# A change to a kernel

A Trainium2 kernel in Tile for eight cores. Each change is traced through the code before it is run; then its result is given, and at the end why.

## The inputs

From the reference program:

~~~python
D_MODEL = 2048
BATCH = 1
SEQ = 256
DEPTH = 2
N_A_LAYERS = DEPTH // 2
N_B_LAYERS = DEPTH - N_A_LAYERS
MLA_HEADS = 16
Q_LORA = 512
KV_LORA = 512
QK_NOPE = 128
QK_ROPE = 64
QK_HEAD = QK_NOPE + QK_ROPE
V_HEAD = 128
MLA_WIDTH = MLA_HEADS * V_HEAD
A_IN_COLS = Q_LORA + KV_LORA + QK_ROPE + MLA_WIDTH
ROPE_THETA = 10000.0
Q_BLOCK = 128
DIL_GROUPS = ((128, 1), (512, 4), (2048, 16))
N_GROUPS = 3
DIL_HEADS = 16
DIL_HEAD_DIM = 128
DIL_WIDTH = DIL_HEADS * DIL_HEAD_DIM
B_Q_COLS = N_GROUPS * DIL_WIDTH
B_IN_COLS = B_Q_COLS + DIL_WIDTH
KV_SHARED_COLS = 2 * N_GROUPS * DIL_WIDTH
LOOKBACK = 128
BAND_BLK = 128
ALIBI_MAX = 8.0
EPS = 1e-6
NEG_INF = -1e30
kernel_name = "yoco_mla_dilated_alibi_hybrid"
_drawn_inputs = setup_float32
def setup_float32(seed: int = 0) -> dict:
    key = jax.random.key(0)
    ks = jax.random.split(key, 20)
    f32 = jnp.float32
    def w(k, shape, fan_in):
        return jax.random.normal(k, shape, f32) * (fan_in ** -0.5)
    def gain(k, shape):
        return 1.0 + 0.02 * jax.random.normal(k, shape, f32)
    nA, nB = N_A_LAYERS, N_B_LAYERS
    return {
        "x": jax.random.normal(ks[0], (BATCH, SEQ, D_MODEL), f32),
        "a_ln": gain(ks[1], (nA, D_MODEL)),
        "a_w_in": w(ks[2], (nA, D_MODEL, A_IN_COLS), D_MODEL),
        "a_ln_q": gain(ks[3], (nA, Q_LORA)),
        "a_w_q_up": w(ks[4], (nA, Q_LORA, MLA_HEADS * QK_HEAD), Q_LORA),
        "a_ln_kv": gain(ks[5], (nA, KV_LORA)),
        "a_w_kv_up": w(ks[6], (nA, KV_LORA, MLA_HEADS * (QK_NOPE + V_HEAD)), KV_LORA),
        "a_q_norm": gain(ks[7], (nA, QK_HEAD)),
        "a_k_norm": gain(ks[8], (nA, QK_HEAD)),
        "a_w_o": w(ks[9], (nA, MLA_WIDTH, D_MODEL), MLA_WIDTH),
        "kv_ln": gain(ks[10], (D_MODEL,)),
        "kv_w": w(ks[11], (D_MODEL, KV_SHARED_COLS), D_MODEL),
        "kv_k_norm": gain(ks[12], (N_GROUPS, DIL_HEAD_DIM)),
        "b_ln": gain(ks[13], (nB, D_MODEL)),
        "b_w_in": w(ks[14], (nB, D_MODEL, B_IN_COLS), D_MODEL),
        "b_q_norm": gain(ks[15], (nB, N_GROUPS, DIL_HEAD_DIM)),
        "b_w_o": w(ks[16], (nB, DIL_WIDTH, D_MODEL), DIL_WIDTH),
    }
def setup_float32(seed=0):
    import zlib
    import numpy as np
    out = dict(_drawn_inputs(seed))
    spreads = {}
    factors = {'a_ln': 8.0,
     'a_ln_q': 8.0,
     'a_ln_kv': 8.0,
     'a_q_norm': 8.0,
     'a_k_norm': 8.0,
     'kv_ln': 8.0,
     'kv_k_norm': 8.0,
     'b_ln': 8.0,
     'b_q_norm': 8.0}
    for name, (base, spread) in spreads.items():
        noise = np.random.default_rng([zlib.crc32(name.encode()), seed]).standard_normal(out[name].shape)
        drawn = base * np.exp(spread * noise) if base else spread * noise
        out[name] = __import__('jax').numpy.asarray(drawn.astype(out[name].dtype))
    for name, factor in factors.items():
        out[name] = (out[name] * factor).astype(out[name].dtype)
    return out
def setup_inputs():
    return {k: jnp.asarray(v).astype(jnp.bfloat16) for k, v in setup_float32(0).items()}
~~~

## The kernel

This version passes the check below.

~~~python
import math
import ml_dtypes
import numpy as np
import concourse.bass as bass
from concourse import mybir
F32 = mybir.dt.float32
F16 = mybir.dt.float16
BF = mybir.dt.bfloat16
ACT = mybir.ActivationFunctionType
ALU = mybir.AluOpType
AX = mybir.AxisListType.X
GROUPS = [list(range(8))]
EPS = 1e-6
NB = 2
KT = 16
DILS = (1, 4, 16)
NEG = -1e30
DEPTH = 4
def input_shard_spec():
    return {}
def _tables():
    p = np.arange(128)
    ident = np.eye(128, dtype=np.float32)
    half = 32
    inv = (10000.0 ** (-np.arange(half, dtype=np.float32) / half)).astype(np.float32)
    rope = []
    for b in range(NB):
        ang = (p + 128 * b).astype(np.float32)[:, None] * inv[None, :]
        c, s = np.cos(ang), np.sin(ang)
        rope += [c, c, -s, s]
    rope = np.concatenate(rope, 1).astype(np.float32)
    i = (128 + p)[:, None]
    j = np.arange(256)[None, :]
    rel = i - j
    mask_a = np.where(rel >= 0, 0.0, NEG).astype(np.float32)
    slopes = 2.0 ** (-8.0 * np.arange(1, 17, dtype=np.float32) / 16.0)
    valid = [(rel >= 0) & (rel % d == 0) & (rel // d <= 128) for d in DILS]
    bias = np.empty((8, 128, 2, 3, 256), np.float32)
    for c in range(8):
        for h in range(2):
            for g in range(3):
                bias[c, :, h, g, :] = np.where(valid[g], -slopes[2 * c + h] * rel, NEG)
    cst = np.concatenate([ident, rope, mask_a], 1).astype(np.float32)
    return ident.astype(ml_dtypes.bfloat16), cst, bias.reshape(8 * 128, 1536)
def kernel(tc, ins, outs):
    nc = tc.nc
    out = outs[0]
    V, S, T = nc.vector, nc.scalar, nc.tensor
    idb_np, cst_np, bias_np = _tables()
    idb_d = nc.inline_tensor(idb_np, name="c_identb")
    cst_d = nc.inline_tensor(cst_np, name="c_consts")
    bias_d = nc.inline_tensor(bias_np, name="c_bias")
    from contextlib import ExitStack
    with ExitStack() as es:
        wp = es.enter_context(tc.sbuf_pool(name="weights", bufs=1))
        ap = es.enter_context(tc.sbuf_pool(name="acts", bufs=1))
        sp = es.enter_context(tc.sbuf_pool(name="small", bufs=2))
        pt = es.enter_context(tc.psum_pool(name="ps_t", bufs=2))
        pm = es.enter_context(tc.psum_pool(name="ps_m", bufs=3))
        psc = es.enter_context(tc.psum_pool(name="ps_s", bufs=1))
        po = es.enter_context(tc.psum_pool(name="ps_o", bufs=1))
        pid = nc.sync.partition_id()
        pidp = nc.gpsimd.partition_id()
        es.enter_context(tc.manual_schedule(engines={mybir.EngineType.PE}))
        def A(shape, dt, name):
            return ap.tile(shape, dt, name=name)
        def W(shape, name, tag=None):
            return wp.tile(shape, BF, name=name, tag=tag or name)
        def tiny(n, name, dt=F32):
            return sp.tile([128, n], dt, name=name, tag=name)
        payc = [A([128, 258], BF, f"payc{b}") for b in range(NB)]
        evc = [A([128, 8, 258], BF, f"evc{b}") for b in range(NB)]
        payo = [A([128, 2, 128], F16, f"payo{b}") for b in range(NB)]
        evo = [A([128, 8, 256], F16, f"evo{b}") for b in range(NB)]
        payh = [A([128, 2, 128], F16, f"payh{b}") for b in range(NB)]
        evh = [A([128, 8, 256], F16, f"evh{b}") for b in range(NB)]
        pays = [A([128, 1], F32, f"pays{b}") for b in range(NB)]
        evs = [A([128, 8, 1], F32, f"evs{b}") for b in range(NB)]
        payg = [A([128, 2, 128], F16, f"payg{b}") for b in range(NB)]
        evg = [evc[b][:, :, 0:256].bitcast(F16) for b in range(NB)]
        payf = [A([128, 256], BF, f"payf{b}") for b in range(NB)]
        evf = [evo[b][:].bitcast(BF) for b in range(NB)]
        S.preload_act_table_set("natural_log_exp_and_others")
        shared = [t[:] for grp in (evc, evo, evh, evs) for t in grp]
        cc = es.enter_context(tc.collective(replica_groups=GROUPS, shared_outs=shared, sems=12))
        sem_it = iter(cc.sems)
        def gather(ev, pay):
            sem = next(sem_it)
            inc = cc.remote_dma_broadcast_einops(ev, pay, remote_sem=sem, repeat="R p f -> S p R f")
            cc.wait_inc(sem, inc, acquire=[ev])
        x_d = ins["x"][0]
        idb = A([128, 128], BF, "idb")
        nc.scalar.dma_start(out=idb[:], in_=idb_d[:, :])
        xt = ap.tile([128, NB, 2048], BF, name="xt", tag="xt")
        w_in = ins["a_w_in"][0].rearrange("(k p) c -> p k c", p=128)
        w_a = W([128, 4096], "w_a", "w_a")
        wc = w_a[:, 0:2048].rearrange("p (k c) -> p k c", k=KT)
        wkv = w_a[:, 2048:4096].rearrange("p (k c) -> p k c", k=4)
        def ldx(b, h):
            nc.sync.dma_start(out=xt[:, b, 1024 * h:1024 * h + 1024], in_=x_d[b * 128:(b + 1) * 128, 1024 * h:1024 * h + 1024])
        ldx(0, 0)
        ldx(0, 1)
        vec = A([62, 128], BF, "vec")
        row = 0
        for nm, n in (("a_ln", 16), ("kv_ln", 16), ("b_ln", 16), ("a_ln_q", 4), ("a_ln_kv", 4),
                      ("kv_k_norm", 3), ("b_q_norm", 3)):
            v_d = ins[nm]
            src = v_d[:, :] if nm == "kv_k_norm" else (v_d[0] if len(v_d.shape) > 1 else v_d[:])
            if len(src.shape) == 1:
                src = src.rearrange("(k p) -> k p", p=128)
            nc.scalar.dma_start(out=vec[row:row + n, :], in_=src)
            row += n
        for h in range(2):
            ks = slice(8 * h, 8 * h + 8)
            nc.sync.dma_start(out=wc[:, ks, :], in_=w_in[:, ks, bass.ds(pid * 128, 128)])
        cst = A([128, 640], F32, "cst")
        nc.scalar.dma_start(out=cst[:], in_=cst_d[:, :])
        gB = A([128, 2, 192], BF, "gB")
        nc.scalar.dma_start(out=gB[:, 0, :], in_=ins["a_q_norm"][0:1, :].to_broadcast([128, 192]))
        nc.scalar.dma_start(out=gB[:, 1, :], in_=ins["a_k_norm"][0:1, :].to_broadcast([128, 192]))
        ldx(1, 0)
        ldx(1, 1)
        chain = []
        def ld(dst, src):
            i = nc.sync.dma_start(out=dst, in_=src)
            if len(chain) >= DEPTH:
                tc.add_manual_dep(i.ins, chain[-DEPTH].ins.name,
                                  mybir.DependencyInfo(mybir.DependencyClass.Sync, mybir.DependencyReason.DATA))
            chain.append(i)
        wg = W([128, KT, 320], "wg", "wg")
        wkv_d = ins["a_w_kv_up"][0].rearrange("(k p) c -> p k c", p=128)
        wq_d = ins["a_w_q_up"][0].rearrange("(k p) c -> p k c", p=128)
        for h in range(4):
            ks = slice(4 * h, 4 * h + 4)
            ld(wg[:, ks, 0:64], w_in[:, ks, 1024:1088])
            ld(wg[:, ks, 64:320], w_in[:, ks, bass.ds(pid * 256 + 1088, 256)])
        for h in range(2):
            ks = slice(2 * h, 2 * h + 2)
            ld(wkv[:, ks], wkv_d[:, ks, bass.ds(pid * 512, 512)])
        wq = W([128, 4, 384], "wq")
        for h in range(2):
            ks = slice(2 * h, 2 * h + 2)
            ld(wq[:, ks], wq_d[:, ks, bass.ds(pid * 384, 384)])
        xs = A([128, NB, 256], BF, "xs")
        ld(xs[:], x_d.rearrange("(b p) c -> p b c", p=128)[:, :, bass.ds(pid * 256, 256)])
        kv_d = ins["kv_w"].rearrange("(k p) (t c) -> p k t c", p=128, t=6)
        bin_d = ins["b_w_in"][0].rearrange("(k p) (t c) -> p k t c", p=128, t=4)
        sl = bass.ds(pid * 256, 256)
        def load_b(dst, src):
            for q in range(4):
                ks = slice(4 * q, 4 * q + 4)
                ld(dst[:, ks], src[:, ks])
        wo = W([128, KT, 256], "wo", "wo")
        load_b(wo[:], ins["a_w_o"][0].rearrange("(k p) c -> p k c", p=128)[:, :, sl])
        wk = W([128, KT, 3, 256], "wk")
        wqb = W([128, KT, 3, 256], "wqb")
        for g in range(3):
            load_b(wk[:, :, g, :], kv_d[:, :, g, sl])
        for g in range(3):
            load_b(wqb[:, :, g, :], bin_d[:, :, g, sl])
        id32 = cst[:, 0:128]
        id16 = A([128, 128], F16, "id16")
        V.tensor_copy(id16[:], idb[:])
        id16q = A([128, 128], F16, "id16q")
        V.tensor_scalar(out=id16q[:], in0=idb[:], scalar1=0.25, scalar2=None, op0=ALU.mult)
        ones = A([128, 1], BF, "ones")
        V.memset(ones[:], 1.0)
        rope_c = [cst[:, 128 + 128 * b:128 + 128 * b + 64] for b in range(NB)]
        rope_s = [cst[:, 192 + 128 * b:192 + 128 * b + 64] for b in range(NB)]
        mask_a = cst[:, 384:640]
        gT = A([128, 62], F32, "gT")
        lnc = A([128, 1], F32, "lnc")
        def rsqrt(dst, src, bias=0.0):
            t = sp.tile([128, 8], F32, name="lnt", tag="lnt")
            n = src.shape[-1]
            S.activation(t[:, 0:n], src, ACT.Ln, bias=bias)
            S.activation(dst, t[:, 0:n], ACT.Exp, scale=-0.5)
        def silu_pre(gps, r, tag):
            nr = tiny(1, "nr")
            V.tensor_scalar(out=nr[:], in0=r, scalar1=-1.0, scalar2=None, op0=ALU.mult)
            e = sp.tile([128, 256], F32, name="sil_e", tag="sil_e")
            S.activation(e[:], gps, ACT.Exp, scale=nr[:])
            V.tensor_scalar(out=e[:], in0=e[:], scalar1=1.0, scalar2=1e18, op0=ALU.add, op1=ALU.min)
            S.activation(e[:], e[:], ACT.Ln)
            S.activation(e[:], e[:], ACT.Exp, scale=-1.0)
            sg = sp.tile([128, 256], F16, name="sil_g", tag="sil_g")
            V.scalar_tensor_tensor(out=sg[:], in0=gps, scalar=r, in1=e[:], op0=ALU.mult, op1=ALU.mult)
            return sg
        def silu_T(sg, dst):
            ps = pt.tile([128, 2, 128], F16, name="sil_p", tag="tp")
            for j in range(2):
                T.transpose(ps[:, j, :], sg[:, 128 * j:128 * j + 128], id16[:])
            S.copy(dst, ps[:])
        xh = ap.tile([128, KT, 256], F16, name="xh", tag="xh")
        xl = ap.tile([128, KT, 256], F16, name="xl", tag="xl")
        sgA = A([128, NB, 2, 128], F16, "sgA")
        krope = A([128, NB, 64], F32, "krope")
        khi = A([128, 3, 256], BF, "khi")
        klo = A([128, 3, 256], BF, "klo")
        vA = A([128, NB, 2, 128], F16, "vA")
        xsT = A([128, 2, 256], F32, "xsT")
        e1s, rxs, ixs, spes, rxq = [], [], [], [], []
        for b in range(NB):
            e1s.append(A([128, 1], F32, f"e1_{b}"))
            rxs.append(A([128, 1], F32, f"rx_{b}"))
            ixs.append(A([128, 1], F32, f"ix_{b}"))
            rxq.append(A([128, 1], F32, f"rxq_{b}"))
            spes.append(A([128, 1], F32, f"spe_{b}"))
        def ropef(dst, src, b, nh):
            c = rope_c[b].unsqueeze(1).to_broadcast([128, nh, 64])
            s0 = rope_s[b][:, 0:32].unsqueeze(1).to_broadcast([128, nh, 32])
            s1 = rope_s[b][:, 32:64].unsqueeze(1).to_broadcast([128, nh, 32])
            t1 = sp.tile([128, 2, 64], F32, name="rp1", tag="rp1")
            t2 = sp.tile([128, 2, 64], F32, name="rp2", tag="rp2")
            V.tensor_tensor(out=t1[:, 0:nh, :], in0=src, in1=c, op=ALU.mult)
            V.tensor_tensor(out=t2[:, 0:nh, 0:32], in0=src[:, :, 32:64], in1=s0, op=ALU.mult)
            V.tensor_tensor(out=t2[:, 0:nh, 32:64], in0=src[:, :, 0:32], in1=s1, op=ALU.mult)
            V.tensor_tensor(out=dst, in0=t1[:, 0:nh, :], in1=t2[:, 0:nh, :], op=ALU.add)
        def a_stage1(b, first=False):
            tk = slice(128 * b, 128 * b + 128)
            cps = pm.tile([128, 128], F32, name="cps", tag="mm")
            def tr(q):
                ps = pt.tile([128, 4, 128], BF, name="xps", tag="tp")
                for i in range(4):
                    k = 4 * q + i
                    T.transpose(ps[:, i, :], xt[:, b, 128 * k:128 * k + 128], idb[:])
                if first and q == 0:
                    pv = po.tile([128, 62], BF, name="pv", tag="o")
                    T.transpose(pv[:], vec[:], idb[0:62, 0:62])
                    V.tensor_copy(gT[:], pv[:])
                    nc.gpsimd.tensor_copy(lnc[:], gT[:, bass.ds(pidp + 48, 1)])
                for i in range(4):
                    k = 4 * q + i
                    S.activation(xh[:, k, tk], ps[:, i, :], ACT.Copy, scale=gT[:, k:k + 1])
                    V.scalar_tensor_tensor(out=xl[:, k, tk], in0=ps[:, i, :], scalar=gT[:, k:k + 1],
                                           in1=xh[:, k, tk], op0=ALU.mult, op1=ALU.subtract)
            def cm(q):
                for k in range(4 * q, 4 * q + 4):
                    T.matmul(cps[:], wc[:, k, :], xh[:, k, tk], start=(k == 0), stop=False)
                    T.matmul(cps[:], wc[:, k, :], xl[:, k, tk], start=False, stop=(k == KT - 1))
            tr(0)
            tr(1)
            cm(0)
            tr(2)
            cm(1)
            tr(3)
            cm(2)
            cm(3)
            sq = sp.tile([128, 128], BF, name="csq", tag="csq")
            S.activation(sq[:], cps[:], ACT.Square)
            V.tensor_scalar(out=payc[b][:, 0:128], in0=cps[:], scalar1=lnc[:], scalar2=None, op0=ALU.mult)
            V.scalar_tensor_tensor(out=payc[b][:, 128:256], in0=cps[:], scalar=lnc[:], in1=payc[b][:, 0:128],
                                   op0=ALU.mult, op1=ALU.subtract)
            ssp = po.tile([128, 1], F32, name="ssp", tag="o")
            T.matmul(ssp[:], sq[:], ones[:], start=True, stop=True)
            V.tensor_copy(payc[b][:, 256:257], ssp[:])
            V.tensor_tensor(out=payc[b][:, 257:258], in0=ssp[:], in1=payc[b][:, 256:257], op=ALU.subtract)
            gather(evc[b][:], payc[b][:])
        def x_stats(b):
            junk = sp.tile([128, 2048], BF, name="xsq", tag="xsq", bufs=1)
            ssx = tiny(1, "ssx")
            S.activation(junk[:], xt[:, b, :], ACT.Square, accum_out=ssx[:])
            V.tensor_scalar(out=ixs[b][:], in0=ssx[:], scalar1=1.0 / 2048, scalar2=EPS, op0=ALU.mult, op1=ALU.add)
            V.tensor_scalar(out=e1s[b][:], in0=ixs[b][:], scalar1=EPS, scalar2=None, op0=ALU.mult)
            rsqrt(rxs[b][:], ixs[b][:])
            V.tensor_scalar(out=rxq[b][:], in0=rxs[b][:], scalar1=192 ** -0.5, scalar2=None, op0=ALU.mult)
        gst = {}
        def a_gate(b):
            tk = slice(128 * b, 128 * b + 128)
            gps = pm.tile([128, 320], F32, name="gps", tag="mm")
            for k in range(KT):
                T.matmul(gps[:], xh[:, k, tk], wg[:, k, :], start=(k == 0), stop=False, skip_group_check=True)
                T.matmul(gps[:, 0:64], xl[:, k, tk], wg[:, k, 0:64], start=False, stop=(k == KT - 1), skip_group_check=True)
            junk2 = sp.tile([128, 64], BF, name="pesq", tag="pesq")
            S.activation(junk2[:], gps[:, 0:64], ACT.Square, scale=rxq[b][:], accum_out=spes[b][:])
            kg = sp.tile([128, 1, 64], F32, name="kg", tag="kg")
            V.scalar_tensor_tensor(out=kg[:, 0, :], in0=gps[:, 0:64], scalar=rxs[b][:], in1=gB[:, 1, 128:192], op0=ALU.mult, op1=ALU.mult)
            ropef(krope[:, b:b + 1, :], kg[:], b, 1)
            gst[b] = silu_pre(gps[:, 64:320], rxs[b][:], f"A{b}")
        def a_gate_T(b):
            tk = slice(128 * b, 128 * b + 128)
            silu_T(gst[b], sgA[:, b])
            ps = pt.tile([128, 2, 128], BF, name="xsp", tag="tp")
            for j in range(2):
                T.transpose(ps[:, j, :], xs[:, b, 128 * j:128 * j + 128], idb[:])
            V.tensor_scalar(out=xsT[:, :, tk], in0=ps[:], scalar1=1.0 / 16, scalar2=None, op0=ALU.mult)
        def softmax(scores, n):
            s = sp.tile([128, 768], F32, name="sbuf_s", tag="sbuf_s")
            (ps, scale, bia) = scores
            m = tiny(1, "mx")
            if len(ps.shape) == 3:
                dst = s[:, 0:n].rearrange("p (g k) -> p g k", g=ps.shape[1])
            else:
                dst = s[:, 0:n]
            if scale is None:
                V.tensor_tensor(out=dst, in0=ps, in1=bia, op=ALU.add)
            else:
                V.scalar_tensor_tensor(out=dst, in0=ps, scalar=scale, in1=bia, op0=ALU.mult, op1=ALU.add)
            V.tensor_reduce(out=m[:], in_=s[:, 0:n], axis=AX, op=ALU.max, negate=True)
            den = tiny(1, "den")
            P = sp.tile([128, 768], F16, name="P", tag="P")
            S.activation(P[:, 0:n], s[:, 0:n], ACT.Exp, bias=m[:], accum_out=den[:])
            dg = sp.tile([128, 128], F16, name="dg", tag="dg")
            V.reciprocal(den[:], den[:])
            V.tensor_scalar(out=dg[:], in0=id16[:], scalar1=den[:], scalar2=None, op0=ALU.mult)
            return P, dg
        def p_transpose(P, dg, n):
            PT = sp.tile([128, 768], F16, name="PT", tag="PT")
            nt = n // 128
            step = 3 if nt == 6 else 4
            for s0 in range(0, nt, step):
                s1 = min(nt, s0 + step)
                pp = pt.tile([128, 512], F32, name="ptp", tag="tp")
                for s in range(s0, s1):
                    T.matmul(pp[:, 128 * (s - s0):128 * (s - s0) + 128], P[:, 128 * s:128 * s + 128], dg[:],
                             start=True, stop=True)
                if s0 == 0:
                    V.tensor_copy(PT[:, 128 * s0:128 * s1], pp[:, 0:128 * (s1 - s0)])
                else:
                    S.copy(PT[:, 128 * s0:128 * s1], pp[:, 0:128 * (s1 - s0)])
            return PT
        def pv_mul(PT, n, vtile, sg, dst):
            nt = n // 128
            o = po.tile([128, 128], F32, name="ops", tag="o")
            for s in range(nt):
                T.matmul(o[:], vtile(s), PT[:, 128 * s:128 * s + 128], start=(s == 0), stop=(s == nt - 1))
            V.scalar_tensor_tensor(out=dst, in0=o[:], scalar=1.0 / 64, in1=sg, op0=ALU.mult, op1=ALU.mult)
        def a_stage2(b):
            nk = 128 * (b + 1)
            qps = pm.tile([128, 2, 192], F32, name="qps", tag="mm")
            kvps = pm.tile([128, 2, 256], F32, name="kvps", tag="mm")
            for i in range(4):
                for hl in range(2):
                    T.matmul(kvps[:], evc[b][:, 4 + i, 128 * hl:128 * hl + 128], wkv[:, i, :],
                             start=(i == 0 and hl == 0), stop=(i == 3 and hl == 1))
            for i in range(4):
                for hl in range(2):
                    T.matmul(qps[:], evc[b][:, i, 128 * hl:128 * hl + 128], wq[:, i, :],
                             start=(i == 0 and hl == 0), stop=(i == 3 and hl == 1))
            red = tiny(2, "red")
            V.tensor_reduce(out=red[:], in_=evc[b][:, :, 256:258].rearrange("p (t r) o -> p t r o", t=2),
                            axis=mybir.AxisListType.XY, op=ALU.add)
            it = tiny(2, "it")
            V.tensor_scalar(out=it[:], in0=red[:], scalar1=1.0 / 512, scalar2=e1s[b][:], op0=ALU.mult, op1=ALU.add)
            tq = tiny(1, "tq")
            V.tensor_scalar(out=tq[:], in0=it[:, 0:1], scalar1=192 * EPS, scalar2=None, op0=ALU.mult)
            w = tiny(1, "w")
            V.tensor_scalar(out=w[:], in0=spes[b][:], scalar1=EPS, scalar2=it[:, 1:2], op0=ALU.add, op1=ALU.mult)
            rkv = tiny(1, "rkv")
            rsqrt(rkv[:], it[:, 1:2])
            sst = tiny(4, "sst")
            jq = sp.tile([128, 192], BF, name="jq", tag="jq")
            R = tiny(8, "R")
            for j in range(2):
                S.activation(jq[:, 0:128], kvps[:, j, 0:128], ACT.Square, scale=192 ** -0.5, accum_out=sst[:, 2 + j:3 + j])
            rsqrt(R[:, 2:4], sst[:, 2:4], w[:])
            kn = sp.tile([128, 2, 128], F32, name="kn", tag="kn", bufs=1)
            kpe = sp.tile([128, 2, 64], F32, name="kpe", tag="kpe", bufs=1)
            for j in range(2):
                V.scalar_tensor_tensor(out=kn[:, j, :], in0=kvps[:, j, 0:128], scalar=R[:, 2 + j:3 + j],
                                       in1=gB[:, 1, 0:128], op0=ALU.mult, op1=ALU.mult)
            V.tensor_scalar(out=R[:, 4:6], in0=R[:, 2:4], scalar1=it[:, 1:2], scalar2=rkv[:], op0=ALU.mult, op1=ALU.mult)
            for j in range(2):
                V.tensor_scalar(out=kpe[:, j, :], in0=krope[:, b, :], scalar1=R[:, 4 + j:5 + j], scalar2=None, op0=ALU.mult)
            qhi = sp.tile([128, 3, 128], BF, name="qhi", tag="qhi", bufs=1)
            qlo = sp.tile([128, 3, 128], BF, name="qlo", tag="qlo", bufs=1)
            tk = slice(128 * b, 128 * b + 128)
            def tsplit(n0, n1, pe, hi, lo):
                ps = pt.tile([128, 3, 128], F32, name="qkp", tag="tp")
                T.transpose(ps[:, 0, :], n0, id32)
                T.transpose(ps[:, 1, :], n1, id32)
                T.transpose(ps[:, 2, :], pe[:].rearrange("p a b -> p (a b)"), id32)
                S.copy(hi, ps[:])
                V.tensor_tensor(out=lo, in0=ps[:], in1=hi, op=ALU.subtract)
            tsplit(kn[:, 0, :], kn[:, 1, :], kpe, khi[:, :, tk], klo[:, :, tk])
            qg = sp.tile([128, 2, 192], F32, name="qg", tag="qg", bufs=1)
            V.tensor_tensor(out=qg[:], in0=qps[:], in1=gB[:, 0, :].unsqueeze(1).to_broadcast([128, 2, 192]), op=ALU.mult)
            qpe = sp.tile([128, 2, 64], F32, name="qpe", tag="qpe", bufs=1)
            ropef(qpe[:], qg[:, :, 128:192], b, 2)
            tsplit(qg[:, 0, 0:128], qg[:, 1, 0:128], qpe, qhi[:], qlo[:])
            for j in range(2):
                S.activation(jq[:], qps[:, j, :], ACT.Square, accum_out=sst[:, j:j + 1])
            rsqrt(R[:, 0:2], sst[:, 0:2], tq[:])
            S.activation(vA[:, b], kvps[:, :, 128:256], ACT.Copy, scale=rkv[:])
            res = []
            for j in range(2):
                sc = psc.tile([128, 256], F32, name="scA", tag="sc")
                pairs = ((qhi, khi), (qhi, klo), (qlo, khi))
                for n, (qa, ka) in enumerate(pairs):
                    T.matmul(sc[:, 0:nk], qa[:, j, :], ka[:, j, 0:nk], start=(n == 0), stop=False)
                for n, (qa, ka) in enumerate(pairs):
                    ps_ = slice(64 * j, 64 * j + 64)
                    T.matmul(sc[:, 0:nk], qa[ps_, 2, :], ka[ps_, 2, 0:nk], start=False, stop=(n == 2))
                res.append(softmax((sc[:, 0:nk], R[:, j:j + 1], mask_a[:, 256 - nk:256]), nk))
            gst["att", b] = res
        def a_stage2b(b):
            nk = 128 * (b + 1)
            res = gst["att", b]
            PTs = [p_transpose(P, dg, nk) for P, dg in res]
            for j in range(2):
                pv_mul(PTs[j], nk, lambda q, j=j: vA[:, q, j, :], sgA[:, b, j, :], payo[b][:, j, :])
            gather(evo[b][:], payo[b][:].rearrange("p a b -> p (a b)"))
        def a_stage3(b):
            tk = slice(128 * b, 128 * b + 128)
            hp = pm.tile([128, 2, 128], F32, name="hp", tag="mm")
            for cb in range(2):
                for k in range(KT):
                    T.matmul(hp[:, cb, :], wo[:, k, 128 * cb:128 * cb + 128], evo[b][:, k // 2, 128 * (k % 2):128 * (k % 2) + 128],
                             start=(k == 0), stop=(k == KT - 1))
            V.scalar_tensor_tensor(out=payh[b][:], in0=hp[:], scalar=4.0, in1=xsT[:, :, tk], op0=ALU.mult, op1=ALU.add)
            gather(evh[b][:], payh[b][:].rearrange("p a b -> p (a b)"))
            sq = sp.tile([128, 2, 128], BF, name="hsq", tag="hsq")
            S.activation(sq[:], payh[b][:], ACT.Square)
            ssp = po.tile([128, 1], F32, name="hss", tag="o")
            for cb in range(2):
                T.matmul(ssp[:], sq[:, cb, :], ones[:], start=(cb == 0), stop=(cb == 1))
            V.tensor_copy(pays[b][:], ssp[:])
            gather(evs[b][:], pays[b][:])
        kTb = A([128, 6, 256], F16, "kTb")
        vB = A([128, NB, 3, 2, 128], F16, "vB")
        sgB = A([128, NB, 2, 128], F16, "sgB")
        class BBlock:
            def __init__(self, b):
                self.b = b
                self.tk = slice(128 * b, 128 * b + 128)
                self.nk = 128 * (b + 1)
                self.hk, self.hb = hk_all[:, b], hb_all[:, b]
                for k in range(KT):
                    src = evh[b][:, k // 2, 128 * (k % 2):128 * (k % 2) + 128]
                    V.tensor_scalar(out=self.hk[:, k, :], in0=src, scalar1=gT[:, 16 + k:17 + k], scalar2=None, op0=ALU.mult)
                    S.activation(self.hb[:, k, :], src, ACT.Copy, scale=gT[:, 32 + k:33 + k])
                mh = tiny(1, "mh")
                V.tensor_reduce(out=mh[:], in_=evs[b][:].rearrange("p r o -> p (r o)"), axis=AX, op=ALU.add)
                V.tensor_scalar(out=mh[:], in0=mh[:], scalar1=1.0 / 2048, scalar2=EPS / 256, op0=ALU.mult, op1=ALU.add)
                self.r16 = tiny(1, "r16")
                rsqrt(self.r16[:], mh[:])
                self.e2 = tiny(1, "e2")
                V.tensor_scalar(out=self.e2[:], in0=mh[:], scalar1=EPS, scalar2=None, op0=ALU.mult)
                self.e2k = tiny(1, "e2k")
                V.tensor_scalar(out=self.e2k[:], in0=mh[:], scalar1=128 * EPS, scalar2=None, op0=ALU.mult)
                self.qTb = sp.tile([128, 6, 128], F16, name="qTb", tag="qTb")
            def chunk(self, parts):
                ps = pm.tile([128, 512], F32, name="bps", tag="mm")
                c0 = 0
                for lhs, rhs in parts:
                    w = rhs(0).free_size()
                    for k in range(KT):
                        T.matmul(ps[:, c0:c0 + w], lhs[:, k, :], rhs(k), start=(k == 0), stop=(k == KT - 1))
                    c0 += w
                return ps
            def norm(self, ps, items):
                n = len(items)
                ss = tiny(4, "bss")
                jb = sp.tile([128, 128], BF, name="jb", tag="jb")
                for i, (isq, t) in enumerate(items):
                    S.activation(jb[:], ps[:, 128 * i:128 * i + 128], ACT.Square, scale=128 ** -0.5 if isq else 1.0,
                                 accum_out=ss[:, i:i + 1])
                nkk = sum(1 for q, _ in items if not q)
                rr = tiny(4, "brr")
                if nkk:
                    rsqrt(rr[:, 0:nkk], ss[:, 0:nkk], self.e2k[:])
                if nkk < n:
                    rsqrt(rr[:, nkk:n], ss[:, nkk:n], self.e2[:])
                nrm = sp.tile([128, 512], F16, name="nrm", tag="nrm")
                for i in range(n):
                    V.tensor_scalar(out=nrm[:, 128 * i:128 * i + 128], in0=ps[:, 128 * i:128 * i + 128],
                                    scalar1=rr[:, i:i + 1], scalar2=None, op0=ALU.mult)
                return nrm
            def norm_T(self, nrm, items):
                n = len(items)
                tp = pt.tile([128, 4, 128], F16, name="btp", tag="tp")
                for i in range(n):
                    T.transpose(tp[:, i, :], nrm[:, 128 * i:128 * i + 128], id16[:])
                for i in range(0, n, 2):
                    isq, t = items[i]
                    dst = self.qTb[:, t:t + 2, :] if isq else kTb[:, t:t + 2, self.tk]
                    gcol = (59 if isq else 56) + t // 2
                    S.activation(dst, tp[:, i:i + 2, :], ACT.Copy, scale=gT[:, gcol:gcol + 1])
            IT = ([(False, 0), (False, 1), (False, 2), (False, 3)],
                  [(False, 4), (False, 5), (True, 0), (True, 1)],
                  [(True, 2), (True, 3), (True, 4), (True, 5)])
            def c0(self):
                self.n0 = self.norm(self.chunk([(self.hk, lambda k: wk[:, k, 0:2, :])]), self.IT[0])
            def t0(self):
                self.norm_T(self.n0, self.IT[0])
            def c1(self):
                self.n1 = self.norm(self.chunk([(self.hk, lambda k: wk[:, k, 2, :]), (self.hb, lambda k: wqb[:, k, 0, :])]), self.IT[1])
            def t1(self):
                self.norm_T(self.n1, self.IT[1])
            def c2(self):
                self.n2 = self.norm(self.chunk([(self.hb, lambda k: wqb[:, k, 1:3, :])]), self.IT[2])
            def t2(self):
                self.norm_T(self.n2, self.IT[2])
            def c3(self):
                b = self.b
                p3 = self.chunk([(self.hb, lambda k: wgb[:, k, :]), (self.hk, lambda k: wv0[:, k, :])])
                self.sg = silu_pre(p3[:, 0:256], self.r16[:], f"B{b}")
                V.tensor_scalar(out=vB[:, b, 0], in0=p3[:, 256:512].rearrange("p (j d) -> p j d", j=2), scalar1=self.r16[:],
                                scalar2=None, op0=ALU.mult)
            def t3(self):
                silu_T(self.sg, sgB[:, self.b])
            def c4(self):
                b = self.b
                p4 = self.chunk([(self.hk, lambda k: wv12[:, k, :, :])])
                V.tensor_scalar(out=vB[:, b, 1], in0=p4[:, 0:256].rearrange("p (j d) -> p j d", j=2), scalar1=self.r16[:],
                                scalar2=None, op0=ALU.mult)
                S.activation(vB[:, b, 2], p4[:, 256:512].rearrange("p (j d) -> p j d", j=2), ACT.Copy, scale=self.r16[:])
            def scores(self, j):
                nk = self.nk
                sc = psc.tile([128, 1024], F32, name="scB", tag="sc")
                for g in range(3):
                    T.matmul(sc[:, nk * g:nk * g + nk], self.qTb[:, 2 * g + j, :], kTb[:, 2 * g + j, 0:nk], start=True, stop=True)
                return softmax((sc[:, 0:3 * nk].rearrange("p (g k) -> p g k", g=3), None, bias[:, j, :, 256 - nk:256]), 3 * nk)
            def ptr(self, pd):
                return p_transpose(pd[0], pd[1], 3 * self.nk)
            def pvm(self, PT, j):
                b, nt = self.b, self.b + 1
                pv_mul(PT, 3 * self.nk, lambda q: vB[:, q % nt, q // nt, j, :], sgB[:, b, j, :], payg[b][:, j, :])
            def send(self):
                gather(evg[self.b], payg[self.b][:].rearrange("p a b -> p (a b)"))
            def proj(self):
                b = self.b
                yp = pm.tile([128, 256], F32, name="yp", tag="mm")
                for k in range(KT):
                    T.matmul(yp[:], evg[b][:, k // 2, 128 * (k % 2):128 * (k % 2) + 128], wo2[:, k, :],
                             start=(k == 0), stop=False, skip_group_check=True)
                for cb in range(2):
                    T.matmul(yp[:, 128 * cb:128 * cb + 128], payh[b][:, cb, :], id16q[:], start=False, stop=(cb == 1),
                             skip_group_check=True)
                S.activation(payf[b][:], yp[:], ACT.Copy, scale=64.0)
                gather(evf[b], payf[b][:])
                nc.sync.dma_start(out=out[0, self.tk, :], in_=evf[b].rearrange("p r c -> p (r c)"))
        a_stage1(0, True)
        a_stage1(1)
        x_stats(0)
        a_gate(0)
        x_stats(1)
        a_stage2(0)
        a_gate(1)
        a_gate_T(0)
        a_stage2b(0)
        a_gate_T(1)
        a_stage2(1)
        a_stage3(0)
        a_stage2b(1)
        hk_all = ap.tile([128, NB, KT, 128], F16, name="hk_all", tag="xh")
        hb_all = ap.tile([128, NB, KT, 128], F16, name="hb_all", tag="xl")
        bias = ap.tile([128, 2, 3, 256], F32, name="bias", tag="xt")
        wgb = W([128, KT, 256], "wgb", "wg")
        load_b(wgb[:, :, :], bin_d[:, :, 3, sl])
        wv12 = W([128, KT, 2, 256], "wv12")
        for g in range(2):
            load_b(wv12[:, :, g, :], kv_d[:, :, 4 + g, sl])
        ld(bias[:], bias_d[bass.ds(pid * 128, 128), :].rearrange("p (h g k) -> p h g k", h=2, g=3))
        wv0 = W([128, KT, 256], "wv0", "w_a")
        load_b(wv0[:, :, :], kv_d[:, :, 3, sl])
        wo2 = W([128, KT, 256], "wo2", "wo")
        load_b(wo2[:, :, :], ins["b_w_o"][0].rearrange("(k p) c -> p k c", p=128)[:, :, sl])
        B0 = BBlock(0)
        B0.c0()
        a_stage3(1)
        B0.c1()
        B0.t0()
        B0.c2()
        B0.t1()
        B0.c3()
        B0.t2()
        s00 = B0.scores(0)
        B0.c4()
        s01 = B0.scores(1)
        B0.t3()
        B1 = BBlock(1)
        B1.c0()
        PT0 = B0.ptr(s00)
        PT1 = B0.ptr(s01)
        B1.c1()
        B0.pvm(PT0, 0)
        B0.pvm(PT1, 1)
        B0.send()
        B1.t0()
        B1.c2()
        B1.t1()
        B1.c3()
        B1.t2()
        s10 = B1.scores(0)
        B0.proj()
        s11 = B1.scores(1)
        B1.t3()
        B1.c4()
        PT0 = B1.ptr(s10)
        PT1 = B1.ptr(s11)
        B1.pvm(PT0, 0)
        B1.pvm(PT1, 1)
        B1.send()
        B1.proj()
~~~

## The check

Each version is built for the chip and then run in the instruction-level simulator with its race detector on. The run must end, and the outputs must be finite and agree with the reference within bounds. A version can fail by a data race, a semaphore race, a deadlock, NaN or inf, wrong values, a read of memory that it has not written, or a refusal by the build. The simulator fills memory that was never written with NaN and refuses most reads of bytes that still belong to an earlier tile. Tile gives a tile its slot at its first write; tiles of one tag take their slots in the order in which the code first writes them, while other ready work may be reordered; a deadlock over slots is found when the kernel is built. The race detector takes semaphore waits and drains, with what follows from them, as order. Queue order serves between TensorE's matmuls and transposes, except in the row-tile case below; on another engine it does not order a compute instruction's write after an earlier compute instruction's read, whatever the distance. It also counts as data races, when nothing orders them, two engines on one PSUM bank and 32-partition quadrant, reads included; two matmuls from different row tiles of one tiling mode into one bank and quadrant; and two Pool instructions in which different Q7 cores both read or both write the same 16 partitions, the cores being counted from each operand's start partition. A wait on an engine's compute instruction covers its earlier compute instructions. Most reads of SBUF or PSUM bytes last written under another tensor's name are refused, padding included.

## Change 1, to the kernel above

~~~diff
--- before.py
+++ after.py
@@ -73,7 +73,9 @@
         payo = [A([128, 2, 128], F16, f"payo{b}") for b in range(NB)]
         evo = [A([128, 8, 256], F16, f"evo{b}") for b in range(NB)]
         payh = [A([128, 2, 128], F16, f"payh{b}") for b in range(NB)]
-        evh = [A([128, 8, 256], F16, f"evh{b}") for b in range(NB)]
+        payk = [A([128, 2, 2, 128], F16, f"payk{b}") for b in range(NB)]
+        evk = [A([128, 8, 256], F16, f"evk{b}") for b in range(NB)]
+        evb = [A([128, 8, 256], F16, f"evb{b}") for b in range(NB)]
         pays = [A([128, 1], F32, f"pays{b}") for b in range(NB)]
         evs = [A([128, 8, 1], F32, f"evs{b}") for b in range(NB)]
         payg = [A([128, 2, 128], F16, f"payg{b}") for b in range(NB)]
@@ -81,28 +83,32 @@
         payf = [A([128, 256], BF, f"payf{b}") for b in range(NB)]
         evf = [evo[b][:].bitcast(BF) for b in range(NB)]
         S.preload_act_table_set("natural_log_exp_and_others")
-        shared = [t[:] for grp in (evc, evo, evh, evs) for t in grp]
-        cc = es.enter_context(tc.collective(replica_groups=GROUPS, shared_outs=shared, sems=12))
+        shared = [t[:] for grp in (evc, evo, evk, evb, evs) for t in grp]
+        cc = es.enter_context(tc.collective(replica_groups=GROUPS, shared_outs=shared, sems=14))
         sem_it = iter(cc.sems)
         def gather(ev, pay):
             sem = next(sem_it)
             inc = cc.remote_dma_broadcast_einops(ev, pay, remote_sem=sem, repeat="R p f -> S p R f")
             cc.wait_inc(sem, inc, acquire=[ev])
         x_d = ins["x"][0]
+        vecA = A([16, 128], BF, "vecA")
+        nc.sync.dma_start(out=vecA[:], in_=ins["a_ln"][0].rearrange("(k p) -> k p", p=128))
         idb = A([128, 128], BF, "idb")
         nc.scalar.dma_start(out=idb[:], in_=idb_d[:, :])
         xt = ap.tile([128, NB, 2048], BF, name="xt", tag="xt")
         w_in = ins["a_w_in"][0].rearrange("(k p) c -> p k c", p=128)
-        w_a = W([128, 4096], "w_a", "w_a")
-        wc = w_a[:, 0:2048].rearrange("p (k c) -> p k c", k=KT)
-        wkv = w_a[:, 2048:4096].rearrange("p (k c) -> p k c", k=4)
+        wc = W([128, KT, 128], "wc", "wc")
+        wkv = W([128, 4, 512], "wkv")
+        for h in range(2):
+            ks = slice(8 * h, 8 * h + 8)
+            nc.sync.dma_start(out=wc[:, ks, :], in_=w_in[:, ks, bass.ds(pid * 128, 128)])
         def ldx(b, h):
             nc.sync.dma_start(out=xt[:, b, 1024 * h:1024 * h + 1024], in_=x_d[b * 128:(b + 1) * 128, 1024 * h:1024 * h + 1024])
         ldx(0, 0)
         ldx(0, 1)
-        vec = A([62, 128], BF, "vec")
+        vec = A([46, 128], BF, "vec")
         row = 0
-        for nm, n in (("a_ln", 16), ("kv_ln", 16), ("b_ln", 16), ("a_ln_q", 4), ("a_ln_kv", 4),
+        for nm, n in (("kv_ln", 16), ("b_ln", 16), ("a_ln_q", 4), ("a_ln_kv", 4),
                       ("kv_k_norm", 3), ("b_q_norm", 3)):
             v_d = ins[nm]
             src = v_d[:, :] if nm == "kv_k_norm" else (v_d[0] if len(v_d.shape) > 1 else v_d[:])
@@ -110,9 +116,6 @@
                 src = src.rearrange("(k p) -> k p", p=128)
             nc.scalar.dma_start(out=vec[row:row + n, :], in_=src)
             row += n
-        for h in range(2):
-            ks = slice(8 * h, 8 * h + 8)
-            nc.sync.dma_start(out=wc[:, ks, :], in_=w_in[:, ks, bass.ds(pid * 128, 128)])
         cst = A([128, 640], F32, "cst")
         nc.scalar.dma_start(out=cst[:], in_=cst_d[:, :])
         gB = A([128, 2, 192], BF, "gB")
@@ -136,7 +139,7 @@
             ld(wg[:, ks, 64:320], w_in[:, ks, bass.ds(pid * 256 + 1088, 256)])
         for h in range(2):
             ks = slice(2 * h, 2 * h + 2)
-            ld(wkv[:, ks], wkv_d[:, ks, bass.ds(pid * 512, 512)])
+            ld(wkv[:, ks, :], wkv_d[:, ks, bass.ds(pid * 512, 512)])
         wq = W([128, 4, 384], "wq")
         for h in range(2):
             ks = slice(2 * h, 2 * h + 2)
@@ -170,6 +173,7 @@
         mask_a = cst[:, 384:640]
         gT = A([128, 62], F32, "gT")
         lnc = A([128, 1], F32, "lnc")
+        gown = A([128, 2, 2], F32, "gown")
         def rsqrt(dst, src, bias=0.0):
             t = sp.tile([128, 8], F32, name="lnt", tag="lnt")
             n = src.shape[-1]
@@ -178,7 +182,7 @@
         def silu_pre(gps, r, tag):
             nr = tiny(1, "nr")
             V.tensor_scalar(out=nr[:], in0=r, scalar1=-1.0, scalar2=None, op0=ALU.mult)
-            e = sp.tile([128, 256], F32, name="sil_e", tag="sil_e")
+            e = sp.tile([128, 256], F32, name="sil_e", tag="sil_e", bufs=1)
             S.activation(e[:], gps, ACT.Exp, scale=nr[:])
             V.tensor_scalar(out=e[:], in0=e[:], scalar1=1.0, scalar2=1e18, op0=ALU.add, op1=ALU.min)
             S.activation(e[:], e[:], ACT.Ln)
@@ -191,8 +195,11 @@
             for j in range(2):
                 T.transpose(ps[:, j, :], sg[:, 128 * j:128 * j + 128], id16[:])
             S.copy(dst, ps[:])
-        xh = ap.tile([128, KT, 256], F16, name="xh", tag="xh")
-        xl = ap.tile([128, KT, 256], F16, name="xl", tag="xl")
+        xT = ap.tile([128, KT, 256], BF, name="xT", tag="xT")
+        wch = W([128, KT, 128], "wch", "wch")
+        wcl = W([128, KT, 128], "wcl", "wcl")
+        wph = W([128, KT, 64], "wph", "wc")
+        wg16 = wg[:].bitcast(F16)
         sgA = A([128, NB, 2, 128], F16, "sgA")
         krope = A([128, NB, 64], F32, "krope")
         khi = A([128, 3, 256], BF, "khi")
@@ -216,51 +223,72 @@
             V.tensor_tensor(out=t2[:, 0:nh, 0:32], in0=src[:, :, 32:64], in1=s0, op=ALU.mult)
             V.tensor_tensor(out=t2[:, 0:nh, 32:64], in0=src[:, :, 0:32], in1=s1, op=ALU.mult)
             V.tensor_tensor(out=dst, in0=t1[:, 0:nh, :], in1=t2[:, 0:nh, :], op=ALU.add)
-        def a_stage1(b, first=False):
+        def warm(n):
+            z = pm.tile([128, 512], F32, name="warm", tag="mm")
+            for i in range(n):
+                T.matmul(z[:], zero[:, 0:128], zero[:], start=True, stop=True)
+        def split_wc(q):
+            for k in range(4 * q, 4 * q + 4):
+                if k % 4 == 3:
+                    V.tensor_scalar(out=wch[:, k, :], in0=wc[:, k, :], scalar1=gT[:, k:k + 1], scalar2=None, op0=ALU.mult)
+                else:
+                    S.activation(wch[:, k, :], wc[:, k, :], ACT.Copy, scale=gT[:, k:k + 1])
+                V.scalar_tensor_tensor(out=wcl[:, k, :], in0=wc[:, k, :], scalar=gT[:, k:k + 1],
+                                       in1=wch[:, k, :], op0=ALU.mult, op1=ALU.subtract)
+        def split_wg():
+            for k in range(KT):
+                V.tensor_scalar(out=wph[:, k, :], in0=wg[:, k, 0:64], scalar1=gT[:, k:k + 1], scalar2=None, op0=ALU.mult)
+                V.scalar_tensor_tensor(out=wg[:, k, 0:64], in0=wg[:, k, 0:64], scalar=gT[:, k:k + 1],
+                                       in1=wph[:, k, :], op0=ALU.mult, op1=ALU.subtract)
+                if k % 2:
+                    V.tensor_scalar(out=wg16[:, k, 64:320], in0=wg[:, k, 64:320], scalar1=gT[:, k:k + 1], scalar2=None, op0=ALU.mult)
+                else:
+                    S.activation(wg16[:, k, 64:320], wg[:, k, 64:320], ACT.Copy, scale=gT[:, k:k + 1])
+        def vec_A():
+            pv = po.tile([128, 16], BF, name="pvA", tag="o")
+            T.transpose(pv[:], vecA[:], idb[0:16, 0:16])
+            V.tensor_copy(gT[:, 0:16], pv[:])
+        def vec_rest():
+            pv = po.tile([128, 46], BF, name="pv", tag="o")
+            T.transpose(pv[:], vec[:], idb[0:46, 0:46])
+            V.tensor_copy(gT[:, 16:62], pv[:])
+            nc.gpsimd.tensor_copy(lnc[:], gT[:, bass.ds(pidp + 48, 1)])
+            nc.gpsimd.tensor_copy(gown[:, 0, :], gT[:, bass.ds(pidp * 2 + 16, 2)])
+            nc.gpsimd.tensor_copy(gown[:, 1, :], gT[:, bass.ds(pidp * 2 + 32, 2)])
+        def x_T(b):
             tk = slice(128 * b, 128 * b + 128)
-            cps = pm.tile([128, 128], F32, name="cps", tag="mm")
-            def tr(q):
+            for q in range(4):
                 ps = pt.tile([128, 4, 128], BF, name="xps", tag="tp")
                 for i in range(4):
                     k = 4 * q + i
                     T.transpose(ps[:, i, :], xt[:, b, 128 * k:128 * k + 128], idb[:])
-                if first and q == 0:
-                    pv = po.tile([128, 62], BF, name="pv", tag="o")
-                    T.transpose(pv[:], vec[:], idb[0:62, 0:62])
-                    V.tensor_copy(gT[:], pv[:])
-                    nc.gpsimd.tensor_copy(lnc[:], gT[:, bass.ds(pidp + 48, 1)])
-                for i in range(4):
-                    k = 4 * q + i
-                    S.activation(xh[:, k, tk], ps[:, i, :], ACT.Copy, scale=gT[:, k:k + 1])
-                    V.scalar_tensor_tensor(out=xl[:, k, tk], in0=ps[:, i, :], scalar=gT[:, k:k + 1],
-                                           in1=xh[:, k, tk], op0=ALU.mult, op1=ALU.subtract)
-            def cm(q):
-                for k in range(4 * q, 4 * q + 4):
-                    T.matmul(cps[:], wc[:, k, :], xh[:, k, tk], start=(k == 0), stop=False)
-                    T.matmul(cps[:], wc[:, k, :], xl[:, k, tk], start=False, stop=(k == KT - 1))
-            tr(0)
-            tr(1)
-            cm(0)
-            tr(2)
-            cm(1)
-            tr(3)
-            cm(2)
-            cm(3)
+                if q % 2:
+                    V.tensor_copy(xT[:, 4 * q:4 * q + 4, tk], ps[:])
+                else:
+                    S.copy(xT[:, 4 * q:4 * q + 4, tk], ps[:])
+        def a_stage1(b):
+            tk = slice(128 * b, 128 * b + 128)
+            cps = pm.tile([128, 128], F32, name="cps", tag="mm")
+            for k in range(KT):
+                T.matmul(cps[:], wch[:, k, :], xT[:, k, tk], start=(k == 0), stop=False)
+                T.matmul(cps[:], wcl[:, k, :], xT[:, k, tk], start=False, stop=(k == KT - 1))
             sq = sp.tile([128, 128], BF, name="csq", tag="csq")
-            S.activation(sq[:], cps[:], ACT.Square)
             V.tensor_scalar(out=payc[b][:, 0:128], in0=cps[:], scalar1=lnc[:], scalar2=None, op0=ALU.mult)
             V.scalar_tensor_tensor(out=payc[b][:, 128:256], in0=cps[:], scalar=lnc[:], in1=payc[b][:, 0:128],
                                    op0=ALU.mult, op1=ALU.subtract)
+            S.activation(sq[:], cps[:], ACT.Square)
             ssp = po.tile([128, 1], F32, name="ssp", tag="o")
             T.matmul(ssp[:], sq[:], ones[:], start=True, stop=True)
             V.tensor_copy(payc[b][:, 256:257], ssp[:])
             V.tensor_tensor(out=payc[b][:, 257:258], in0=ssp[:], in1=payc[b][:, 256:257], op=ALU.subtract)
             gather(evc[b][:], payc[b][:])
         def x_stats(b):
-            junk = sp.tile([128, 2048], BF, name="xsq", tag="xsq", bufs=1)
-            ssx = tiny(1, "ssx")
-            S.activation(junk[:], xt[:, b, :], ACT.Square, accum_out=ssx[:])
-            V.tensor_scalar(out=ixs[b][:], in0=ssx[:], scalar1=1.0 / 2048, scalar2=EPS, op0=ALU.mult, op1=ALU.add)
+            ssx = tiny(2, "ssx")
+            for h in range(2):
+                junk = sp.tile([128, 768], F32, name="xsq", tag="sbuf_s")
+                S.activation(junk[:, 0:512].bitcast(BF), xt[:, b, 1024 * h:1024 * h + 1024], ACT.Square, accum_out=ssx[:, h:h + 1])
+            V.tensor_tensor(out=ixs[b][:], in0=ssx[:, 0:1], in1=ssx[:, 1:2], op=ALU.add)
+            V.tensor_scalar(out=ixs[b][:], in0=ixs[b][:], scalar1=1.0 / 2048, scalar2=EPS, op0=ALU.mult, op1=ALU.add)
             V.tensor_scalar(out=e1s[b][:], in0=ixs[b][:], scalar1=EPS, scalar2=None, op0=ALU.mult)
             rsqrt(rxs[b][:], ixs[b][:])
             V.tensor_scalar(out=rxq[b][:], in0=rxs[b][:], scalar1=192 ** -0.5, scalar2=None, op0=ALU.mult)
@@ -269,8 +297,9 @@
             tk = slice(128 * b, 128 * b + 128)
             gps = pm.tile([128, 320], F32, name="gps", tag="mm")
             for k in range(KT):
-                T.matmul(gps[:], xh[:, k, tk], wg[:, k, :], start=(k == 0), stop=False, skip_group_check=True)
-                T.matmul(gps[:, 0:64], xl[:, k, tk], wg[:, k, 0:64], start=False, stop=(k == KT - 1), skip_group_check=True)
+                T.matmul(gps[:, 64:320], xT[:, k, tk], wg16[:, k, 64:320], start=(k == 0), stop=False, skip_group_check=True)
+                T.matmul(gps[:, 0:64], xT[:, k, tk], wph[:, k, :], start=False, stop=False, skip_group_check=True)
+                T.matmul(gps[:, 0:64], xT[:, k, tk], wg[:, k, 0:64], start=False, stop=(k == KT - 1), skip_group_check=True)
             junk2 = sp.tile([128, 64], BF, name="pesq", tag="pesq")
             S.activation(junk2[:], gps[:, 0:64], ACT.Square, scale=rxq[b][:], accum_out=spes[b][:])
             kg = sp.tile([128, 1, 64], F32, name="kg", tag="kg")
@@ -349,7 +378,7 @@
             rkv = tiny(1, "rkv")
             rsqrt(rkv[:], it[:, 1:2])
             sst = tiny(4, "sst")
-            jq = sp.tile([128, 192], BF, name="jq", tag="jq")
+            jq = sp.tile([128, 192], BF, name="jq", tag="jq", bufs=1)
             R = tiny(8, "R")
             for j in range(2):
                 S.activation(jq[:, 0:128], kvps[:, j, 0:128], ACT.Square, scale=192 ** -0.5, accum_out=sst[:, 2 + j:3 + j])
@@ -408,7 +437,10 @@
                     T.matmul(hp[:, cb, :], wo[:, k, 128 * cb:128 * cb + 128], evo[b][:, k // 2, 128 * (k % 2):128 * (k % 2) + 128],
                              start=(k == 0), stop=(k == KT - 1))
             V.scalar_tensor_tensor(out=payh[b][:], in0=hp[:], scalar=4.0, in1=xsT[:, :, tk], op0=ALU.mult, op1=ALU.add)
-            gather(evh[b][:], payh[b][:].rearrange("p a b -> p (a b)"))
+            for g, ev in ((0, evk), (1, evb)):
+                for cb in range(2):
+                    V.tensor_scalar(out=payk[b][:, g, cb, :], in0=payh[b][:, cb, :], scalar1=gown[:, g, cb:cb + 1], scalar2=None, op0=ALU.mult)
+                gather(ev[b][:], payk[b][:, g].rearrange("p a b -> p (a b)"))
             sq = sp.tile([128, 2, 128], BF, name="hsq", tag="hsq")
             S.activation(sq[:], payh[b][:], ACT.Square)
             ssp = po.tile([128, 1], F32, name="hss", tag="o")
@@ -424,11 +456,8 @@
                 self.b = b
                 self.tk = slice(128 * b, 128 * b + 128)
                 self.nk = 128 * (b + 1)
-                self.hk, self.hb = hk_all[:, b], hb_all[:, b]
-                for k in range(KT):
-                    src = evh[b][:, k // 2, 128 * (k % 2):128 * (k % 2) + 128]
-                    V.tensor_scalar(out=self.hk[:, k, :], in0=src, scalar1=gT[:, 16 + k:17 + k], scalar2=None, op0=ALU.mult)
-                    S.activation(self.hb[:, k, :], src, ACT.Copy, scale=gT[:, 32 + k:33 + k])
+                self.hk = evk[b][:].rearrange("p r (c t) -> p (r c) t", c=2)
+                self.hb = evb[b][:].rearrange("p r (c t) -> p (r c) t", c=2)
                 mh = tiny(1, "mh")
                 V.tensor_reduce(out=mh[:], in_=evs[b][:].rearrange("p r o -> p (r o)"), axis=AX, op=ALU.add)
                 V.tensor_scalar(out=mh[:], in0=mh[:], scalar1=1.0 / 2048, scalar2=EPS / 256, op0=ALU.mult, op1=ALU.add)
@@ -530,30 +559,35 @@
                 S.activation(payf[b][:], yp[:], ACT.Copy, scale=64.0)
                 gather(evf[b], payf[b][:])
                 nc.sync.dma_start(out=out[0, self.tk, :], in_=evf[b].rearrange("p r c -> p (r c)"))
-        a_stage1(0, True)
+        vec_A()
+        for q in range(4):
+            split_wc(q)
+        x_T(0)
+        vec_rest()
+        a_stage1(0)
+        x_T(1)
         a_stage1(1)
+        split_wg()
         x_stats(0)
+        x_stats(1)
         a_gate(0)
-        x_stats(1)
+        a_gate(1)
         a_stage2(0)
-        a_gate(1)
         a_gate_T(0)
+        a_gate_T(1)
         a_stage2b(0)
-        a_gate_T(1)
         a_stage2(1)
         a_stage3(0)
         a_stage2b(1)
-        hk_all = ap.tile([128, NB, KT, 128], F16, name="hk_all", tag="xh")
-        hb_all = ap.tile([128, NB, KT, 128], F16, name="hb_all", tag="xl")
         bias = ap.tile([128, 2, 3, 256], F32, name="bias", tag="xt")
         wgb = W([128, KT, 256], "wgb", "wg")
         load_b(wgb[:, :, :], bin_d[:, :, 3, sl])
+        wv0 = ap.tile([128, KT, 256], BF, name="wv0", tag="xT")
+        load_b(wv0[:, :, :], kv_d[:, :, 3, sl])
+        ld(bias[:], bias_d[bass.ds(pid * 128, 128), :].rearrange("p (h g k) -> p h g k", h=2, g=3))
         wv12 = W([128, KT, 2, 256], "wv12")
         for g in range(2):
             load_b(wv12[:, :, g, :], kv_d[:, :, 4 + g, sl])
-        ld(bias[:], bias_d[bass.ds(pid * 128, 128), :].rearrange("p (h g k) -> p h g k", h=2, g=3))
-        wv0 = W([128, KT, 256], "wv0", "w_a")
-        load_b(wv0[:, :, :], kv_d[:, :, 3, sl])
         wo2 = W([128, KT, 256], "wo2", "wo")
         load_b(wo2[:, :, :], ins["b_w_o"][0].rearrange("(k p) c -> p k c", p=128)[:, :, sl])
         B0 = BBlock(0)
~~~

### Trace

1. The diff, in order.
- `evh` is replaced by `payk` (F16, 1024 B each), `evk` and `evb` (4096 B each). `shared` lists `evk` and `evb`, and `sems` goes from 12 to 14.
- `vecA` [16,128] is loaded alone; `vec` shrinks to 46 rows.
- `w_a` becomes `wc` and `wkv`, and the `wc` loads move earlier.
- `gown` [128,2,2] is new. `sil_e` and `jq` drop to one buffer.
- `xh`/`xl` go. `xT`, `wch`, `wcl`, `wph` (tag "wc") and the view `wg16` arrive.
- `warm`, `split_wc`, `split_wg`, `vec_A`, `vec_rest` and `x_T` are new. `a_stage1` and `x_stats` are rewritten; `xsq` goes to tag "sbuf_s".
- `a_gate` has three matmuls per k. `a_stage3` gathers two scaled payloads.
- `BBlock` uses views of `evk`/`evb` in place of `hk_all`/`hb_all`.
- The call order changes: `a_gate(1)` and `a_gate_T(1)` move earlier. `wv0` goes to tag "xT" in the acts pool.

2. Names. Does anything still name a removed object? `evh`, `hk_all`, `hb_all`, `w_a`, `xh` and `xl` have no remaining use. `warm` names `zero`, which no printed line defines, but no line calls `warm`, so the name is never looked up.

3. Semaphores. `gather` takes one per call: evc 2, evo 2, evk 2, evb 2, evs 2, evg 2, evf 2, which is 14. `sems=14` closes it, and none is reused.

4. SBUF space, growth first.
- Removed: w_a 8192, xh and xl 16384, evh 8192, xsq 4096, one sil_e 1024, one jq 384, together 38272.
- Added: wc, wkv, wch, wcl 16384; xT 8192; evk and evb 16384; payk 2048; vecA 256; gown 32, together 43296.
- The growth is about 5 KB, so the total is needed.

Weights: wc, wkv, wch, wcl 16384; wg 10240; wq 3072; wo 8192; wk and wqb 49152; wv12 16384. Sum 103424.

Acts, padded to 32 B:
- Communication: payc 1088, evc 8256, payo 1024, evo 8192, payh 1024, payk 2048, evk 8192, evb 8192, pays and evs 128, payg 1024, payf 1024. Sum 40192.
- Others: vecA, idb, vec 768; xt 8192; cst 2560; gB 768; xs 1024; id16 and id16q 512; ones 32; gT 256; lnc and gown 64; xT 8192; sgA 1024; krope 512; khi and klo 3072; vA 1024; xsT 2048; ten scalars 320; kTb and vB 6144; sgB 1024. Sum 37536.

Small:
- Eighteen tiny tags of 64: 1152.
- sil_e 1024, sil_g 1024, rp1 and rp2 2048, csq 512, pesq 256, kg 512, sbuf_s 6144, P 3072, dg 512, PT 3072, jq 384, kn 1024, kpe 512, qhi and qlo 1536, qg 1536, qpe 512, hsq 1024, qTb 3072, jb 512, nrm 2048. Sum 30336.
- Together 31488.

The total is 103424 + 77728 + 31488 = 212640. The Trainium skill's SBUF page leaves about 208 KiB after the descriptor scratch. It fits in about 212,800 B, by about 200 B, if nothing unseen takes space. A second `jq` buffer would have pushed it over.

5. PSUM space: the pools keep 2 + 3 + 2 + 1 = 8 banks. `pvA` and `pv` use tag "o", one bank, one after the other.

6. Gains. `vec_A` transposes 16 rows into `gT[:, 0:16]`. `vec` holds 16+16+4+4+3+3 = 46 rows, sent to columns 16..61. So kv_ln starts at 16, b_ln at 32, a_ln_q at 48, a_ln_kv at 52, kv_k_norm at 56 and b_q_norm at 59, matching `pidp + 48` and `gcol`. `gown[:, 0, :]` reads columns 16+2·pid and the next; core 7 reads 30 and 31. `gown[:, 1, :]` reads 46 and 47 there. The Pool operands lie in SBUF and start at partition 0, so each Q7 core stays on its own partitions.

7. `split_wc`: k=0 to 2 write `wch` on ScalarE, k=3 on VectorE, and so on to k=15 on VectorE. Each `wcl` is the residual. Every slice is written before `a_stage1` reads it. Both parts are BF, about 16 bits together; x is exact in BF and `payc` is itself a BF pair. Precision stays adequate.

8. `wph` shares the slot of `wc`. Could it overwrite too early? All readers of `wc` are in `split_wc`, which precedes `split_wg` in the code. The slot is released only after them, and nothing among them needs `wph`, so there is no cycle.

9. `split_wg` in place. For k=0, `wph` reads `wg[:, 0, 0:64]`, then the residual replaces the same elements at the same addresses. Columns 64:320 become F16 through `wg16`, element for element, both 2 bytes wide. `a_gate` reads columns 0:64 through `wg` and 64:320 through `wg16`, the views that wrote them. Tile orders the VectorE and ScalarE writes before TensorE, since both are views of one tile.

10. The accumulation in `a_gate`. At k=0 the start matmul writes only `gps[:, 64:320]`; the next writes 0:64 with `start=False`. Does it add stale data? The PSUM page says the first-matmul flag clears the bits of the whole 2 KiB bank over the written quadrants. M is 128, so all four quadrants are cleared and 0:64 is overwritten. The residual matmul then adds. At k=7 and k=15 all three add, since no second start occurs. The open point resolves in favour of the code.

11. `x_T`: four BF transposes fill [128,4,128], copied whole into `xT` for q=0..3 and both blocks. All of `xT` is written before its readers. Even runs of 128 suit the paired 2-byte transpose writes, as do 16 and 46.

12. `x_stats`: each half writes 1024 BF into `junk[:, 0:512]`, 2048 B. Nothing reads it. Both columns of `ssx` are written before the add. Later `s` tiles write `[0:n]` before reading it.

13. Order and slots. "mm" goes cps0, cps1, gps0, gps1, kvps0, qps0; the readers of each are emitted before the next wrap needs the slot. `sil_g` holds sg0 and sg1 in two buffers until `a_gate_T`. `sil_e` finishes in `a_gate(0)` before `a_gate(1)`. `a_stage2b(0)` still precedes `a_stage2(1)`, so two `P` and two `dg` suffice.

14. `evk`/`evb`. `payh[:, cb, :]` holds features 256·pid + 128·cb + p, so gain column 2·pid + cb is right. The view with k = 2r + c steps 128 uniformly and matches the old `k // 2`, `k % 2`. The products equal the old `hk`/`hb`, and `proj` keeps unscaled `payh`. TensorE reads after `acquire=[ev]`, as stated by `gather`.

15. Reuse by other cores. `evg` lands in `evc[b]`, and `evf` in `evo[b]`. A sender of `evg` has received all `evk[b]`, each made after that core's `evo` reads, which follow its `evc` reads. The removed `evh` wait is replaced by these two.

16. Loads. `wv0` waits for `xT`'s readers, `bias` for `xt`'s, `wgb` for `wg`'s. All precede them in TensorE order. `wo2`, still last, waits for `a_stage3(1)`, which needs none of these loads.

17. Weighing. No certain fault was found. The riskiest access is the no-start matmul into `gps[:, 0:64]`, closed by `start=(k == 0)` on the same bank just before. The residual doubts are the margin of about 200 B and the unseen collective code. The forecast is a pass.

Verdict before the run: it passes the check (chance of passing: 83 in 100).

### Result

The version passed the check.

## Why change 1 passed

A near version read memory that it had not written, or went out of bounds:

~~~text
concourse.bass_interp.WorkerFailure: Worker process crashed during simulation: 1 (exit code 1), 2 (exit code 1), 3 (exit code 1), 4 (exit code 1), 6 (exit code 1), 7 (exit code 1), 8 (exit code 1)
Worker 1 raised RuntimeError: Attempt to read data for sbuf tensor lnc_228 (id: 48) accessed memory that's uninitialized
(The other workers' errors are in this exception's `raised`, and on stderr.)
~~~

From that version to this one:

~~~diff
--- before.py
+++ after.py
@@ -564,6 +564,6 @@
             split_wc(q)
         x_T(0)
+        vec_rest()
         a_stage1(0)
-        vec_rest()
         x_T(1)
         a_stage1(1)
~~~

The fragile place is `lnc`. In the kernel before the change, `a_stage1(0, True)` filled it through `if first and q == 0:`, ahead of its readers in the same call. The change moves that write into `vec_rest`, while `a_stage1` still reads it in `V.tensor_scalar(out=payc[b][:, 0:128], ..., scalar1=lnc[:], ...)` and in the residual after it. Only the call order now puts writer before reader.

The passing order is `x_T(0)`, `vec_rest()`, `a_stage1(0)`. Tile records dependencies from accesses as it traces the code, so the VectorE read is made to wait for the Pool copy from `gT`, which in turn waits for `V.tensor_copy(gT[:, 16:62], pv[:])`.

The near version differs only in calling `vec_rest()` after `a_stage1(0)`. The first `payc[0]` instructions are then traced with no writer of `lnc` before them, and the later copy is ordered behind that read. The message names `lnc_228` as uninitialized; it does not name the instruction. Only the two `payc` instructions in `a_stage1` read `lnc`, and the second takes `payc[b][:, 0:128]` from the first, so that `tensor_scalar` is the first reader. The deciding rule, that a VectorE read of an SBUF tile before any write is refused, comes from the check and the message; that ordering follows traced accesses is Tile's documented behaviour.

On a chip. No chip run of this version is shown, and a pass in the simulator leaves that open.

The trace in hindsight. The forecast was right. Step 16 puts all the readers in TensorE order, but `x_stats` reads `xt` on ScalarE, and `split_wg` reads `wg` on VectorE and ScalarE. Those calls also stand before the loads, and a slot is released only after every reader, so its conclusion holds. The space recount gives 103424 + 77728 + 31488 = 212640 B, which leaves about 200 B of about 212,800 B, and fourteen `gather` calls match `sems=14`. The trace missed the closest risk: step 6 checks which `gT` columns `lnc` and `gown` read, but no step closes that `vec_rest()` is called before `a_stage1(0)`. Steps 7 and 11 do make that check for `wch` and `xT`. The pass shows that the tiles fit in this build, and shows no failure in the simulator from the unseen collective code on which steps 14 and 15 rest.

To carry over. When a write leaves a function that still reads the value and becomes its own helper, check in the call list that the helper is called before the first reader, because Tile orders a read only behind writes already traced.
